# A change to a kernel

A Trainium2 kernel in raw Bass. Each change is traced through the code before it is run; then its result is given, and at the end why.

## The inputs

From the reference program:

~~~python
D_MODEL = 2048
BATCH = 1
SEQ = 256
DEPTH = 1
MIX_WIDTH = D_MODEL
DIFF_WIDTH = MIX_WIDTH // 2
MLA_WIDTH = MIX_WIDTH - DIFF_WIDTH
DIFF_HEAD_DIM = 64
DIFF_V_DIM = 2 * DIFF_HEAD_DIM
DIFF_HEADS = DIFF_WIDTH // DIFF_V_DIM
DIFF_ROT_DIM = DIFF_HEAD_DIM // 4
ROPE_THETA = 500000.0
LAMBDA_INIT_STD = 0.1
MLA_V_DIM = 128
MLA_HEADS = MLA_WIDTH // MLA_V_DIM
MLA_NOPE_DIM = 128
MLA_ROPE_DIM = 64
MLA_ROPE_THETA = 10000.0
Q_LORA_RANK = D_MODEL // 4
KV_LORA_RANK = D_MODEL // 8
D_FF = 4 * D_MODEL
Q_BLOCK = 128
NORM_EPS = 1e-6
N_MOD = 6
DIFF_Q_COLS = DIFF_HEADS * 2 * DIFF_HEAD_DIM
DIFF_K_COLS = DIFF_HEADS * 2 * DIFF_HEAD_DIM
DIFF_V_COLS = DIFF_HEADS * DIFF_V_DIM
IN_COLS = DIFF_Q_COLS + DIFF_K_COLS + DIFF_V_COLS + Q_LORA_RANK + KV_LORA_RANK + MLA_ROPE_DIM
HEAD_DIM = 64
A_Q_HEADS = 12
A_KV_HEADS = 4
A_GROUP = A_Q_HEADS // A_KV_HEADS
WINDOW = 128
BLOCK = 128
B_HEADS = 12
C_HEADS = 4
C_HEAD_DIM = 128
MEM_TOKENS = 256
N_BRANCHES = 3
EPS = 1e-6
def setup_inputs(seed=0):
    out = dict(first_inputs(seed))
    for name, value in second_inputs(seed + 1).items():
        if name != "x":
            out[name + "_2"] = value
    return out
def setup_inputs(seed=0):
    import zlib
    import numpy as np
    out = dict(_drawn_inputs(seed))
    spreads = {}
    factors = {'g_norm_mix': 8.0,
     'lambda_q1': 46.634,
     'lambda_k1': 64.0,
     'lambda_q2': 8.0,
     'lambda_k2': 8.0,
     'g_diff_sub': 7.286,
     'g_q_a': 8.0,
     'g_kv_a': 8.0,
     'g_norm_ffn': 3.498,
     'g_final': 2.795,
     'norm_gain_2': 7.348,
     'mem_norm_gain_2': 8.0,
     'q_gain_a_2': 8.0,
     'k_gain_a_2': 8.0,
     'sinks_a_2': 64.0,
     'q_gain_b_2': 8.0,
     'k_gain_b_2': 8.0,
     'q_gain_c_2': 8.0,
     'k_gain_c_2': 8.0}
    for name, (base, spread) in spreads.items():
        noise = np.random.default_rng([zlib.crc32(name.encode()), seed]).standard_normal(out[name].shape)
        drawn = base * np.exp(spread * noise) if base else spread * noise
        out[name] = __import__('jax').numpy.asarray(drawn.astype(out[name].dtype))
    for name, factor in factors.items():
        out[name] = (out[name] * factor).astype(out[name].dtype)
    return out
~~~

## The kernel

This version passes the check below. Parts that the changes do not touch are left out, as marked.

~~~python
from collections import deque
from contextlib import ExitStack
import numpy as np
import concourse.bass as bass
from concourse import mybir
F32 = mybir.dt.float32
F32R = mybir.dt.float32r
I32 = mybir.dt.int32
ALU = mybir.AluOpType
ACT = mybir.ActivationFunctionType
AX = mybir.AxisListType.X
P = 128
D = 2048
EPS = 1e-6
LAM0 = 0.8 - 0.6 * float(np.exp(-0.0))
NRAW, NSPLIT = 4, 3
# ... lines 17 to 24 left out
class Queue:
    def __init__(self, sem):
        self.sem, self.n, self.items = sem, 0, []
    def put(self, fn, *waits, mark=True):
        flat = []
        for w in waits:
            flat += w if isinstance(w, list) else [w]
        self.items.append((flat, fn, self.sem if mark else None, 1))
        self.n += mark
        return (self.sem, self.n)
# ... lines 35 to 41 left out
    def tok(self):
        return (self.sem, self.n)
    def run(self, eng):
        seen = {}
        for waits, fn, sem, by in self.items:
            for s, v in waits:
                if v > seen.get(id(s), 0):
                    eng.wait_ge(s, v)
                    seen[id(s)] = v
            ins = fn(eng)
            if sem is not None:
                ins.then_inc(sem, by)
class Bank:
    def __init__(self, ap):
        self.ap, self.free, self.busy = ap, [], False
    def release(self, tokens):
        self.free, self.busy = tokens, False
class Lhs:
    def __init__(self, hi, lo, n):
        self.hi, self.lo, self.ready, self.free = hi, lo, [None] * (n // 2), []
# ... lines 62 to 64 left out
def build(nc, ctx, a, out):
    def sb(name, shape, dt=F32, scope=ctx):
        return scope.enter_context(nc.sbuf_tensor(name, shape, dt))
    def sem(name):
        return ctx.enter_context(nc.semaphore(name))
    PE, AC, DV, PO = (Queue(sem(f"s_{n}")) for n in ("pe", "act", "dve", "pool"))
    SP = Queue(None)
    xf_dram = nc.dram_tensor("xf_scratch", (2 * P, D), F32, kind="Internal").ap()
    lhsA = Lhs(sb("lhsA_hi", [P, 16, 256], F32R), sb("lhsA_lo", [P, 16, 256], F32R), 16)
# ... lines 74 to 84 left out
    mkT = sb("mkT", [P, 4, 256])
# ... lines 86 to 95 stand in the diff
    used = [0]
# ... lines 97 to 100 left out
    turn = {}
# ... lines 102 to 126 stand in the diff
    raw_sem = [[sem(f"s_raw{i}"), 0] for i in range(NRAW)]
    raw_free = [[] for _ in range(NRAW)]
    state = dict(load=0, split=0, nsplit=0, unit=0)
    landed, halves, read = {}, {}, {}
    def load_to(i):
        while state["load"] < min(i, len(plan)):
# ... lines 133 to 135 left out
            landed[j] = SP.dma(dst, src.rearrange("(k p) n -> p k n", p=P), raw_sem[j % NRAW], raw_free[j % NRAW])
            state["load"] += 1
    def consume():
        j = state["split"]
        kind, _, n, what = plan[j]
        load_to(j + NRAW)
        src = raw[:, j % NRAW, 0:2 * n]
        if kind == "w":
            s = state["nsplit"]
            hi, lo = whi[:, s % NSPLIT, 0:2 * n], wlo[:, s % NSPLIT, 0:2 * n]
            free = read[s - NSPLIT] if s >= NSPLIT else []
            t_hi = AC.put(lambda e: e.activation(hi, src, ACT.Copy), landed[j], free)
            t_lo = DV.put(lambda e: e.tensor_tensor(lo, src, hi.bitcast(F32), ALU.subtract), landed[j], t_hi, free)
            halves[j] = (s, t_lo)
            raw_free[j % NRAW] = [t_lo]
            state["nsplit"] += 1
        else:
            raw_free[j % NRAW] = [ada_part(src, landed[j], *what)]
        state["split"] += 1
        if sums_due and j >= sums_due[0][0]:
            ada_reduce(*sums_due.popleft()[1])
        load_to(j + 1 + NRAW)
    def consume_to(i):
        while state["split"] < min(i, len(plan)):
            consume()
    def ahead_of(j):
        i = j + 1
        while i < len(plan) and plan[i][0] == "a":
# ... lines 164 to 181 stand in the diff
            pair = i + u["k_off"] // 2
            while lhs.ready[pair] is None:
                pump(1, 3)
            for kk in range(2):
                k = 2 * i + kk
                ka = k + u["k_off"]
# ... lines 188 to 202 left out
        lhs.free = [tok]
# ... lines 204 to 206 left out
    def rsqrt(ss, n, scale, dst, *waits):
        v, y, t = (x[:, 0:n] for x in nwt)
        k = DV.put(lambda e: e.tensor_scalar(v, ss, scale, EPS, ALU.mult, ALU.add), *waits)
# ... lines 210 to 217 left out
    def split_from(bank, n_k, scales, lhs, k0, tok, extra=()):
# ... lines 219 to 230 left out
    def turn_rows(bank, blocks, *waits):
        for i, src in enumerate(blocks):
            o = bank.ap[:, i * P:i * P + P]
            tok = PE.put(lambda e, o=o, s=src: e.transpose(o, s, ident), *waits, bank.free, mark=i == len(blocks) - 1)
        return tok
    def evac2(par, tok, n, dst, *waits, scale=None):
        s0 = 1.0 if scale is None else scale[0]
        t0 = AC.put(lambda e: e.activation(dst[:, 0, :], G[2 * par][:, 0:n], ACT.Copy, scale=s0), tok, *waits)
        if scale is None:
            t1 = DV.put(lambda e: e.tensor_copy(dst[:, 1, :], G[2 * par + 1][:, 0:n]), tok, *waits)
        else:
            t1 = DV.put(lambda e: e.tensor_scalar(dst[:, 1, :], G[2 * par + 1][:, 0:n], scale[1], None, ALU.mult),
                        tok, *waits)
        gfree[par] = [t0, t1]
        return [t0, t1]
    lhs_mem = Lhs(None, None, 16)
    lhs_q, lhs_kv, lhs_f, lhs_yz, lhs_y = (Lhs(None, None, n) for n in (4, 2, 16, 16, 16))
    def mix(us, adas, first=0):
        built = []
        total = sum((k[1] if isinstance(k, tuple) else k) // 2 for *_, k, _ in us)
        at = done = 0
        for w, c0, n, K, lhs in us:
            k_off, K = K if isinstance(K, tuple) else (0, K)
            u = dict(n=n, K=K, lhs=lhs, tiles=[], k_off=k_off)
            for k0 in range(0, K, 2):
                u["tiles"].append(len(plan))
                plan.append(("w", w[(k_off + k0) * P:(k_off + k0 + 2) * P, c0:c0 + n], n, None))
                at += 1
                while done < len(adas) and done * total < len(adas) * at:
                    ada(*adas[done])
                    done += 1
            built.append(u)
        return built
    def parts(cs):
        return [(c, k0) for c in cs for k0 in range(0, 16, 2)]
# ... lines 266 to 277 stand in the diff
                    parts([20, 21, 22, 23]) if g == 0 else [])
# ... lines 279 to 298 left out
    early = ExitStack()
    acc = [Bank(sb(f"acc{i}", [P, 2, 512], F32, early)) for i in range(2)]
    region = sb("region", [P, 11264], F32, early)
    start = ExitStack()
    accs, sums_due = deque(), deque()
    ada_done = {}
# ... lines 305 to 310 left out
        for kk in range(2):
# ... lines 312 to 325 left out
    def ada_token(c):
# ... lines 327 to 342 stand in the diff
                    tok = PE.put(lambda e, i=i, m=m: e.matmul(T.ap[:, m:m + 1], b.ap[:, i, P * m:P * m + P],
# ... lines 344 to 347 left out
            dst, bias = mods[:, c4:c4 + 4], vec[:, c4:c4 + 4]
# ... lines 349 to 354 left out
            else:
# ... lines 356 to 362 stand in the diff
        misc.append(c)
        return q.dma(dst, src, c, *waits)
# ... lines 365 to 382 left out
    T.free = [k]
# ... lines 384 to 393 left out
    k = DV.put(lambda e: e.tensor_tensor(vec[:, V_GG:V_GG + 16], vec[:, V_GG:V_GG + 16], vec[:, V_N2:V_N2 + 16],
# ... lines 395 to 402 stand in the diff
    t_m = load(AC, ms[:, :, :], a["mem_2"][0].rearrange("(t p) d -> p t d", p=P))
    posi = small[:, used[0]:used[0] + 2].bitcast(I32)
    used[0] += 2
# ... lines 406 to 412 stand in the diff
    sink = sm(12)
    t_sink = load(AC, sink, a["sinks_a_2"].to_broadcast([P, 12]))
# ... lines 415 to 421 stand in the diff
        k = DV.put(lambda e, t=t: e.tensor_scalar(ang[:, 40 * t:40 * t + 40], inv, posf[:, t:t + 1], None, ALU.mult),
# ... lines 423 to 446 left out
    ssx, ssm, rx, rm = sm(4), sm(4), sm(2), sm(2)
    consume_to(4)
    for src, ss, tl in ((ms, ssm, t_m), (xs, ssx, t_x)):
        for t in range(2):
            for q in range(2):
                kx = AC.put(lambda e, t=t, q=q, src=src, ss=ss: e.activation(
                    hn_sq.ap[:, :], src[:, t, 1024 * q:1024 * q + 1024], ACT.Square,
# ... lines 454 to 460 stand in the diff
# ... lines 461 to 467 left out
    t_rm = k
    for t in range(2):
# ... lines 470 to 476 stand in the diff
        sq = sq_.ap[:, 0:n * width].rearrange("p (n w) -> p n w", w=width)
# ... lines 478 to 490 left out
    hns = [Bank(sm(32)) for _ in range(2)]
# ... lines 492 to 498 stand in the diff
                                                    b.ap[:, :], ACT.Copy, scale=vec[:, V_KGC:V_KGC + 1]), k, t_vec)
# ... lines 500 to 503 left out
    par, tok = run(u_mem[0])
    r = take(rows)
# ... lines 506 to 512 stand in the diff
    def modulated(j, src, src_tok, sec, ready=None):
# ... lines 514 to 520 stand in the diff
        for i in range(2):
            kk = 2 * j + i
# ... lines 523 to 533 left out
        lhsA.ready[j] = tl
    for j in range(8):
        bg.append(modulated(j, [xs[:, t, (2 * j + i) * P:(2 * j + i + 1) * P] for i in range(2) for t in range(2)],
# ... lines 537 to 555 stand in the diff
            sin = trig[:, t, c0 + half:c0 + 2 * half].rearrange("p (a w) -> p a w", a=1).to_broadcast([P, segs, half])
# ... lines 557 to 564 left out
    def normed(r, ks, n, d0, extra=()):
# ... lines 566 to 573 left out
        for t in range(2):
# ... lines 575 to 580 stand in the diff
    def g_kvlat(r, ks):
        kr = rope(r.ap[:, :, 256:288].rearrange("p t (s w) -> p t s w", s=1),
                  r.ap[:, :, 288:320].rearrange("p t (s w) -> p t s w", s=1), 1, 32, 16, ks)
# ... lines 584 to 598 stand in the diff
            split_from(b, 2, [vec[:, c0 + i:c0 + i + 1] for i in range(2)], lhs, k0, tok, [lhsA.free, t_vec])
    def g_qk(r, ks, dst, h0, scale, name):
        v = r.ap[:, :, 0:512].rearrange("p t (s w) -> p t s w", w=64)
        k = rope(v[:, :, :, 0:8], v[:, :, :, 8:16], 8, 8, 0, ks)
# ... lines 603 to 640 stand in the diff
                    pb.ap[:, i, :], b.ap[:, 256 * t:256 * t + 256], ACT.Exp, bias=m.ap[:, i:i + 1],
# ... lines 642 to 647 left out
        for t in range(2):
            kt = DV.put(lambda e, t=t: e.tensor_scalar(pb.ap[:, 2 + t, :], pb.ap[:, 2 + t, :], s.ap[:, 2 + t:3 + t], None,
                                                       ALU.mult), k)
            kt = DV.put(lambda e, t=t: e.scalar_tensor_tensor(out=pb.ap[:, t, :], in0=pb.ap[:, t, :],
# ... lines 652 to 665 stand in the diff
                    O.ap[:, P * t:P * t + P], pt.ap[:, 256 * i + P * t:256 * i + P * t + P],
# ... lines 667 to 669 left out
        dst = oro[:, :, P * h:P * h + P]
        k = DV.put(lambda e: e.tensor_copy(dst, O.ap[:, 0:256].rearrange("p (t d) -> p t d", t=2)), tok, fence)
        for t in range(2):
# ... lines 673 to 681 stand in the diff
            b = rd[:, 8 * t:8 * t + 8].rearrange("p (h a) -> p h a", a=1).to_broadcast([P, 8, P])
# ... lines 683 to 705 stand in the diff
        km = DV.put(lambda e: e.reduce_max(m.ap[:, 0:2], b.ap[:, :].rearrange("p (a b) -> p a b", a=2), AX),
                    tok, m.free)
        km = DV.put(lambda e: e.tensor_scalar(m.ap[:, 0:2], m.ap[:, 0:2], -scale, None, ALU.mult), km)
# ... lines 709 to 715 left out
# ... lines 716 to 734 stand in the diff
            o = dst[:, t, d0:d0 + dh]
# ... lines 736 to 742 left out
        O.release([k])
# ... lines 744 to 750 stand in the diff
        yield
        split_from(T, 2, [1.0, 1.0], lhsA, 8 + 2 * p, tok)
    def row_unit(u, **kw):
        par, tok = run(u, **kw)
        r = take(rows)
        return r, evac2(par, tok, u["n"], r.ap[:, :, 0:u["n"]], r.free)
    def sum_parts(u, c0, dst, *waits):
        par, tok = u
        gfree[par] = [DV.put(lambda e, t=t: e.tensor_tensor(dst[:, t, :], G[2 * par + t][:, :],
                                                            part[:, t, c0:c0 + 512], ALU.add),
                             tok, t_of["part", c0], *waits) for t in range(2)]
        return gfree[par]
    for i in range(6):
        par, tok = run(u_h0[i], width=3)
# ... lines 765 to 840 stand in the diff
        par, tok = run(u, **kw)
# ... lines 842 to 857 left out
        gfree[par] = fr
        x_tok[j] = toks
    def norm_rows(dst, *waits):
        k = DV.put(lambda e: e.reduce_sum(dst, ssr.rearrange("p (t j) -> p t j", j=4), AX), *waits)
        return rsqrt(dst, 2, 1.0 / D, dst, k)
    for j in range(4):
        add_in(u_out[j], j, gt, True, lambda j=j: ada_token(8 + j))
    drain()
    k = norm_rows(rr1, [t_of["ssr", j] for j in range(4)])
    lhsA.ready = [None] * 8
# ... lines 868 to 870 left out
        kr = [AC.put(lambda e: e.activation(r.ap[:, 0, :], xc[0], ACT.Copy, scale=rr1[:, 0:1]), k_rr, r.free, x_tok[jc]),
              DV.put(lambda e: e.tensor_scalar(r.ap[:, 1, :], xc[1], rr1[:, 1:2], None, ALU.mult), k_rr, r.free,
                     x_tok[jc])]
# ... lines 874 to 878 left out
    for c in range(12, 20):
# ... lines 880 to 891 stand in the diff
# ... lines 892 to 899 left out
# ... lines 900 to 906 stand in the diff
# ... lines 907 to 919 left out
        lhs_f.ready = [None] * 8
# ... lines 921 to 935 left out
    rfin, r2, r2h, rx2 = sm(2), sm(2), sm(2), sm(2)
    drain()
# ... lines 938 to 947 left out
# ... lines 948 to 953 stand in the diff
    mid = ExitStack()
# ... lines 955 to 968 left out
        par, tok = run(u)
# ... lines 970 to 979 left out
        gfree[par] = fr
        t_of["z"] = k
    def unit2(name):
        u = u_2[name]
        par, tok = run(u)
        r = take(rows)
        return r, evac2(par, tok, u["n"], r.ap[:, :, 0:u["n"]], r.free, t_r2, scale=r2s)
# ... lines 987 to 998 stand in the diff
# ... lines 999 to 1023 left out
    def g_c(r, ks, h0, off, also=()):
# ... lines 1025 to 1030 left out
    def forget(r, ks):
# ... lines 1032 to 1034 left out
        kk = DV.put(lambda e: e.tensor_scalar(fe, fl, -1.0, None, ALU.mult), k)
        kk = DV.put(lambda e: e.tensor_tensor(fe, fe, fl, ALU.max), kk)
        kk = AC.put(lambda e: e.activation(fe, fe, ACT.Exp, scale=-1.0), kk)
        kk = AC.put(lambda e: e.activation(fe, fe, ACT.Ln, bias=1.0), kk)
        return k, kk
    def g_f(k, kk):
# ... lines 1041 to 1047 stand in the diff
        yield
# ... lines 1049 to 1055 stand in the diff
        maps = [(0, 128), (128, 256)]
# ... lines 1057 to 1099 left out
        ks = ke
# ... lines 1101 to 1104 left out
        else:
# ... lines 1106 to 1119 stand in the diff
                O.ap[:, 64 * n:64 * n + 64], pt.ap[:, c0:c0 + P], vals[:, i, v0:v0 + 64], start=i == 0,
# ... lines 1121 to 1129 left out
# ... lines 1130 to 1145 stand in the diff
        yield
# ... lines 1147 to 1150 left out
        r, ks = unit2(f"a{i}")
        bg.append(g_a(r, ks, i))
    par, tok = run(u_2["va"])
    t_va = evac2(par, tok, 256, va, t_r2, fence, scale=r2s)
    drain(width=1)
# ... lines 1156 to 1159 left out
    r, ks = unit2("fc")
    drain()
# ... lines 1162 to 1166 left out
    r, ks = unit2("c1")
    bg.append(g_c(r, ks, 2, 0))
    for i in range(2):
        for n, dst, col, nm in (("q", qbT, V_QGB, "qbT"), ("k", kbT, V_KGB, "kbT")):
            r, ks = unit2(f"{n}b{i}")
            bg.append(g_b(r, ks, dst, 3 * i, col, nm))
        par, tok = run(u_2[f"vb{i}"])
        t_vb = evac2(par, tok, 384, vb[:, :, 384 * i:384 * i + 384], t_r2, fence, scale=r2s)
    drain()
# ... lines 1176 to 1179 left out
        par, tok = run(u)
        ks = [AC.put(lambda e, t=t: e.activation(b.ap[:, t, :], G[2 * par + t][:, :], ACT.Tanh, scale=r2h[:, t:t + 1]),
                     tok, b.free, t_r2) for t in range(2)]
        gfree[par] = ks
        b.tok = ks
# ... lines 1185 to 1189 left out
    drain()
    for p in range(3, 8):
        bg.append(turn_z(2 * p))
    drain()
    fence = [PE.tok(), AC.tok(), DV.tok(), PO.tok()]
# ... lines 1195 to 1198 left out
    xo = [Bank(sb(f"xo{i}", [P, 2, 512], F32, late)) for i in range(2)]
# ... lines 1200 to 1206 stand in the diff
            yield
# ... lines 1208 to 1210 left out
        b.tok = PO.dma(b.ap[:, :, :], xf_dram.rearrange("(t p) d -> p t d", p=P)[:, :, 512 * j:512 * j + 512],
                       xcnts[j % 2], b.free, fence)
# ... lines 1213 to 1244 left out
    drain()
    ocnt = [sem("s_out"), 0]
    for j in range(4):
        par, tok = run(u_o2[j])
# ... lines 1249 to 1252 left out
        b.free = [SP.dma(out[0].rearrange("(t p) d -> p t d", p=P)[:, :, 512 * j:512 * j + 512], b.ap[:, :, :], ocnt,
                         [k])]
# ... lines 1255 to 1308 left out
~~~

## The check

Each version is built for the chip and then run in the instruction-level simulator with its race detector on. The run must end, and the outputs must be finite and agree with the reference within bounds. A version can fail by a data race, a semaphore race, a deadlock, NaN or inf, wrong values, a read of memory that it has not written, or a refusal by the build. The simulator fills memory that was never written with NaN and refuses most reads of bytes that still belong to an earlier tile. The race detector takes semaphore waits and drains, with what follows from them, as order. Queue order serves between TensorE's matmuls and transposes, except in the row-tile case below; on another engine it does not order a compute instruction's write after an earlier compute instruction's read, whatever the distance. It also counts as data races, when nothing orders them, two engines on one PSUM bank and 32-partition quadrant, reads included; two matmuls from different row tiles of one tiling mode into one bank and quadrant; and two Pool instructions in which different Q7 cores both read or both write the same 16 partitions, the cores being counted from each operand's start partition. A wait on an engine's compute instruction covers its earlier compute instructions. Most reads of SBUF or PSUM bytes last written under another tensor's name are refused, padding included.

## Change 1, to the kernel above

~~~diff
--- before.py
+++ after.py
@@ -86,10 +86,13 @@
     mv = sb("mv", [P, 2, 512])
     hn_sq = Bank(sb("hn_sq", [P, 1024]))
     trig = sb("trig", [P, 2, 80])
+    SQ = [hn_sq]
     rot = [sb(f"rot{i}", [P, 128]) for i in range(4)]
     G = [ctx.enter_context(nc.psum_tensor(f"g{i}", [P, 512], F32)) for i in range(4)]
     gfree = [[], []]
+    GB = [Bank(g) for g in G]
     S0, S1, T, O = (Bank(ctx.enter_context(nc.psum_tensor(n, [P, 512], F32))) for n in ("pS0", "pS1", "pT", "pO"))
+    SB, TB, OB, SOB = [S0, S1], [T], [O], [S0, S1, O]
     ident = cst[:, C_ID:C_ID + 128]
     ones = cst[:, C_ONE:C_ONE + 128]
     tri = cst[:, C_U:C_U + 256]
@@ -102,25 +105,42 @@
     def nxt(ring):
         turn[id(ring)] = turn.get(id(ring), -1) + 1
         return ring[turn[id(ring)] % len(ring)]
-    def grab(b):
-        if isinstance(b, list):
-            b = nxt(b)
+    def grab(ring):
+        while all(b.busy for b in ring):
+            yield
+        b = nxt(ring)
         while b.busy:
-            yield
+            b = nxt(ring)
         b.busy = True
         return b
+    def grab2(ring):
+        while sum(not b.busy for b in ring) < 2:
+            yield
+        b = yield from grab(ring)
+        c = yield from grab(ring)
+        return b, c
     def idle(ring):
         while True:
             b = nxt(ring)
             if not b.busy:
                 return b
-    def take(b):
-        if isinstance(b, list):
-            b = nxt(b)
+    def take(ring):
+        while all(b.busy for b in ring):
+            pump(1, 4)
+        b = nxt(ring)
         while b.busy:
-            pump(1, 4)
+            b = nxt(ring)
         b.busy = True
         return b
+    def lend():
+        for i, b in enumerate(GB):
+            b.free = list(gfree[i // 2])
+        SB.extend(GB[0:2])
+        TB.append(GB[2])
+        OB.append(GB[3])
+    def give_back():
+        for ring in (SB, TB, OB):
+            ring[:] = [b for b in ring if b not in GB]
     plan = []
     def ada(c, k0):
         plan.append(("a", a["w_ada"][0, k0 * P:(k0 + 2) * P, 512 * c:512 * c + 512], 512, (c, k0)))
@@ -164,18 +184,38 @@
             i += 1
         return i + 1
     bg = deque()
+    started, counts, t_of = set(), {}, {}
     def pump(n=1, width=2):
         for _ in range(n):
-            for g in list(bg)[:width]:
-                if next(g, "end") == "end":
-                    bg.remove(g)
-    def drain(upto=None, width=2):
-        while bg and (upto is None or upto in bg):
+            live = 0
+            for g in list(bg):
+                if live < width or g in started:
+                    started.add(g)
+                    live += 1
+                    if next(g, "end") == "end":
+                        bg.remove(g)
+    def spare():
+        if state["split"] < len(plan) and plan[state["split"]][0] == "a":
+            consume()
+    def drain(width=2):
+        while bg:
             pump(1, width)
+            spare()
+    def mark(name, tok):
+        counts[name] = counts.get(name, 0) + 1
+        t_of[name] = tok
+    def need(name, n):
+        while counts.get(name, 0) < n:
+            yield
     def run(u, steps=1, width=2):
         par = state["unit"] % 2
         state["unit"] += 1
         lhs, n, K = u["lhs"], u["n"], u["K"]
+        for b in GB[2 * par:2 * par + 2]:
+            while b.busy:
+                pump(1, 4)
+            gfree[par] = gfree[par] + b.free
+            b.free = []
         for i, j in enumerate(u["tiles"]):
             consume_to(ahead_of(j))
             s, t_lo = halves[j]
@@ -266,12 +306,15 @@
     w_mkv, w_in, w_out = a["w_mem_kv_2"][0], a["w_in"][0], a["w_out"][0]
     u_mem = mix([(w_mkv, 0, 512, 16, lhs_mem), (w_mkv, 512, 512, 16, lhs_mem)], parts([0, 4, 1, 5]))
     A_ = lhsA
-    u_h0 = mix([(w_in, 512 * i, 512, (0, 8), A_) for i in range(6)], parts([2, 6, 3, 7]))
-    u_in = mix([(w_in, 3072, 512, 16, A_), (w_in, 3584, 320, 16, A_)]
-               + [(w_in, 512 * i, 512, (8, 8), A_) for i in range(6)], parts([12, 16, 13, 17, 14]))
-    u_q = mix([(a["w_q_b"][0], 384 * i, 384, 4, lhs_q) for i in range(4)]
-              + [(a["w_kv_b"][0], 512 * i, 512, 2, lhs_kv) for i in range(4)], parts([18, 15, 19]))
-    u_out = mix([(w_out, 512 * i, 512, 16, A_) for i in range(4)], parts([8, 9, 10, 11]))
+    u_h0 = mix([(w_in, 512 * i, 512, (0, 8), A_) for i in range(5)], parts([2, 6, 3, 7]))
+    u_h0 += mix([(w_in, 2560, 512, (0, 8), A_)], parts([12])[:4])
+    u_in = mix([(w_in, 512 * i, 512, (8, 8), A_) for i in range(6)], parts([12, 16, 13])[4:])
+    u_in += mix([(w_in, 3072, 512, 16, A_), (w_in, 3584, 320, 16, A_)], parts([17]))
+    u_q = mix(sum([[(a["w_q_b"][0], 384 * i, 384, 4, lhs_q), (a["w_kv_b"][0], 512 * i, 512, 2, lhs_kv)]
+                   for i in range(4)], []), parts([14]))
+    for part_ in parts([8, 9, 10, 11]):
+        ada(*part_)
+    u_out = mix([(w_out, 512 * i, 512, 16, A_) for i in range(4)], parts([18, 15, 19]))
     u_f1, u_f2 = [], []
     for g in range(4):
         u_f1 += mix([(a["w_ff1"][0], 512 * (4 * g + i), 512, 16, A_) for i in range(4)],
@@ -327,16 +370,16 @@
         while c not in ada_done:
             ada_reduce(*sums_due.popleft()[1])
         return ada_done[c]
-    gate = {}
+    gate_bias = {}
     def ada_reduce(c, b):
-        take(T)
+        T = take(TB)
         if c // 4 in (2, 5):
             j = c % 4
             for i in range(2):
                 tok = PE.put(lambda e, i=i: e.matmul(T.ap[:, :], ones, b.ap[:, i, :], start=i == 0, stop=i == 1),
                              b.tok, T.free, t_cst)
-            dst = gate["ap"][:, 512 * j:512 * j + 512]
-            ada_done[c] = DV.put(lambda e: e.tensor_tensor(dst, T.ap[:, :], dst, ALU.add), tok, gate["bias"][c // 4])
+            dst = gt[:, 512 * j:512 * j + 512]
+            ada_done[c] = DV.put(lambda e: e.tensor_tensor(dst, T.ap[:, :], dst, ALU.add), tok, gate_bias[c // 4])
         else:
             for m in range(4):
                 for i in range(2):
@@ -356,7 +399,8 @@
                 ada_done[c] = t
         T.release([ada_done[c]])
         b.free = [tok]
-    vrow = region[:, 4096:4352]
+    vrow = region[:, 10240:10496]
+    gt = region[:, 0:2048]
     misc = []
     def load(q, dst, src, *waits):
         c = [sem(f"s_ld{len(misc)}"), 0]
@@ -395,8 +439,8 @@
                                          ALU.mult), k)
     t_vec = DV.put(lambda e: e.tensor_scalar(vec[:, V_QGC:V_QGC + 1], vec[:, V_QGC:V_QGC + 1], 128.0 ** -0.5, None,
                                              ALU.mult), k)
-    xs = region[:, 0:4096].rearrange("p (t d) -> p t d", t=2)
-    ms = region[:, 4864:8960].rearrange("p (t d) -> p t d", t=2)
+    xs = region[:, 6144:10240].rearrange("p (t d) -> p t d", t=2)
+    ms = region[:, 0:4096].rearrange("p (t d) -> p t d", t=2)
     lhs_mem.hi = sb("lhsM_hi", [P, 16, 256], F32R, start)
     lhs_mem.lo = sb("lhsM_lo", [P, 16, 256], F32R, start)
     t_x = load(AC, xs[:, :, :], a["x"][0].rearrange("(t p) d -> p t d", p=P))
@@ -406,7 +450,7 @@
     pcnt = [sem("s_pos"), 0]
     for t in range(2):
         t_pos = AC.dma(posi[:, t:t + 1], a["positions"][0, t * P:t * P + P].rearrange("(p a) -> p a", a=1), pcnt)
-    lamv = region[:, 4352:4608].rearrange("p (a b) -> p a b", a=4)
+    lamv = region[:, 10496:10752].rearrange("p (a b) -> p a b", a=4)
     lcnt = [sem("s_lam"), 0]
     for i, n in enumerate(("lambda_q1", "lambda_k1", "lambda_q2", "lambda_k2")):
         t_lam = AC.dma(lamv[:, i, :], a[n].to_broadcast([P, 64]), lcnt)
@@ -415,7 +459,7 @@
     bfor = sm(12)
     t_bfor = load(AC, bfor, a["b_forget_2"].to_broadcast([P, 12]))
     posf, ang = sm(2), sm(80)
-    red = [region[:, 4608:4688], region[:, 4688:4768]]
+    red = [region[:, 10752:10832], region[:, 10832:10912]]
     inv = cst[:, C_INV:C_INV + 40]
     k = DV.put(lambda e: e.tensor_copy(posf, posi), t_pos)
     for t in range(2):
@@ -454,7 +498,7 @@
                     accum_out=ss[:, 2 * t + q:2 * t + q + 1]), tl, [AC.tok()])
     hn_sq.free = [kx]
     def mem_turned(j):
-        b = yield from grab((S0, S1, O)[j % 3])
+        b = yield from grab(SOB)
         tok = turn_rows(b, [ms[:, t, (2 * j + i) * P:(2 * j + i + 1) * P] for i in range(2) for t in range(2)], t_m, t_cst)
         yield
         split_from(b, 2, [vec[:, V_MN + 2 * j + i:V_MN + 2 * j + i + 1] for i in range(2)], lhs_mem, 2 * j, tok,
@@ -470,7 +514,7 @@
         t_xs = PO.put(lambda e, t=t: e.tensor_scalar(xs[:, t, :], xs[:, t, :], rx[:, t:t + 1], None, ALU.mult), k)
     def heads_norm(r, segs, width, tok, off=0):
         st = yield from grab(hns)
-        sq_ = yield from grab(hn_sq)
+        sq_ = yield from grab(SQ)
         n = 2 * segs
         ss, rr = st.ap[:, 0:n], st.ap[:, 16:16 + n]
         v = r.ap[:, :, off:off + segs * width].rearrange("p t (s w) -> p t s w", w=width)
@@ -492,7 +536,7 @@
     def mem_keys(r, tok):
         yield from heads_norm(r, 4, 128, tok)
         for j in range(2):
-            b = yield from grab((S0, S1)[j])
+            b = yield from grab(SB)
             k = turn_rows(b, [r.ap[:, t, (2 * j + i) * P:(2 * j + i + 1) * P] for i in range(2) for t in range(2)], r.norm)
             yield
             k2 = AC.put(lambda e, b=b, j=j: e.activation(mkT[:, 2 * j:2 * j + 2, :].rearrange("p a b -> p (a b)"),
@@ -506,7 +550,7 @@
     ks = evac2(par, tok, 512, r.ap, t_rm, r.free, scale=(rm[:, 0:1], rm[:, 1:2]))
     bg.append(mem_keys(r, ks))
     par, tok = run(u_mem[1])
-    t_mv = evac2(par, tok, 512, mv, t_rm, scale=(rm[:, 0:1], rm[:, 1:2]))
+    t_of["mv"] = evac2(par, tok, 512, mv, t_rm, scale=(rm[:, 0:1], rm[:, 1:2]))
     consume_to(state["split"] + 1)
     for c in (0, 4, 1, 5):
         ada_token(c)
@@ -514,7 +558,7 @@
         cs = [4 * sec + (sec // 2) * 4 + j // 2, 4 * sec + (sec // 2) * 4 + 4 + j // 2]
         while any(c not in ada_done for c in cs):
             yield
-        b = yield from grab((S0, S1, O)[j % 3])
+        b = yield from grab(SOB)
         tok = turn_rows(b, src, src_tok)
         yield
         tm = yield from grab(tmps)
@@ -537,19 +581,20 @@
                             [t_xs], 0))
     fence = [PE.tok(), AC.tok(), DV.tok(), PO.tok()]
     start.close()
-    region2 = sb("region2", [P, 8192], F32, early)
-    part = region[:, 4864:11008].rearrange("p (t d) -> p t d", t=2)
+    att = ExitStack()
+    region2 = sb("region2", [P, 8192], F32, att)
+    part = region[:, 0:6144].rearrange("p (t d) -> p t d", t=2)
+    oro = region[:, 2048:6144].rearrange("p (t d) -> p t d", t=2)
+    vm = region[:, 6144:8192].rearrange("p (t d) -> p t d", t=2)
+    qnT = region[:, 8192:10240].rearrange("p (h q) -> p h q", h=8)
+    qrT = region[:, 10240:11264].rearrange("p (h q) -> p h q", h=4)
     qT, kT = (region2[:, 2048 * i:2048 * i + 2048].rearrange("p (h q) -> p h q", h=8) for i in range(2))
     dv = region2[:, 4096:6144].rearrange("p (t d) -> p t d", t=2)
-    krT = region2[:, 6144:6400]
-    lat = region2[:, 6400:7936].rearrange("p (t d) -> p t d", t=2)
-    qnT, knT = (region[:, 2048 * i:2048 * i + 2048].rearrange("p (h q) -> p h q", h=8) for i in range(2))
-    vm = region[:, 4096:6144].rearrange("p (t d) -> p t d", t=2)
-    oro = region[:, 6144:10240].rearrange("p (t d) -> p t d", t=2)
-    qrT = region[:, 10240:11264].rearrange("p (h q) -> p h q", h=4)
+    lat = region2[:, 6144:7680].rearrange("p (t d) -> p t d", t=2)
+    knT = region2[:, 6144:8192].rearrange("p (h q) -> p h q", h=8)
+    krT = hn_sq.ap[:, 0:256]
     lhs_q.hi, lhs_q.lo = lhsA.hi[:, 8:12, :], lhsA.lo[:, 8:12, :]
     lhs_kv.hi, lhs_kv.lo = lhsA.hi[:, 12:14, :], lhsA.lo[:, 12:14, :]
-    t_of = {}
     def rope(x1, x2, segs, half, c0, tok):
         for t in range(2):
             cos = trig[:, t, c0:c0 + half].rearrange("p (a w) -> p a w", a=1).to_broadcast([P, segs, half])
@@ -575,6 +620,7 @@
             k = DV.put(lambda e, t=t: e.tensor_scalar(lat[:, t, d0:d0 + n], r.ap[:, t, 0:n], rq[:, t:t + 1], None,
                                                       ALU.mult), k, fence)
         t_of["lat", d0] = k
+        mark("lat", k)
     def g_lat(r, ks):
         yield from normed(r, ks, 512, 0)
         r.release([t_of["lat", 0]])
@@ -584,15 +630,15 @@
         kr = PO.put(lambda e: e.tensor_copy(r.ap[:, :, 320:384], r.ap[:, :, 256:320]), kr)
         yield from normed(r, ks, 256, 512)
         yield
-        yield from grab(S1)
-        tok = turn_rows(S1, [r.ap[:, t, 256:384] for t in range(2)], kr)
-        yield
-        t_of["krT"] = AC.put(lambda e: e.activation(krT[:, :], S1.ap[:, 0:256], ACT.Copy), tok, fence)
-        S1.release([t_of["krT"]])
+        b = yield from grab(SB)
+        tok = turn_rows(b, [r.ap[:, t, 256:384] for t in range(2)], kr)
+        yield
+        mark("krT", AC.put(lambda e: e.activation(krT, b.ap[:, 0:256], ACT.Copy), tok, hn_sq.free))
+        b.release([t_of["krT"]])
         r.release([tok, t_of["lat", 512]])
     def latents_turned():
-        for p, b in enumerate((S0, S1, T)):
-            take(b)
+        for p in range(3):
+            b = take(SB)
             lhs, c0, k0 = (lhs_q, V_QA + 2 * p, 2 * p) if p < 2 else (lhs_kv, V_KVA, 0)
             tok = turn_rows(b, [lat[:, t, (2 * p + i) * P:(2 * p + i + 1) * P] for i in range(2) for t in range(2)],
                             t_of["lat", 0], t_of["lat", 512])
@@ -603,38 +649,37 @@
         yield
         yield
         for p in range(2):
-            b = yield from grab((S0, S1)[p])
+            b = yield from grab(SB)
             tok = turn_rows(b, [r.ap[:, t, (2 * p + i) * P:(2 * p + i + 1) * P] for i in range(2) for t in range(2)], k)
             yield
             o = dst[:, h0 + 2 * p:h0 + 2 * p + 2, :].rearrange("p a b -> p (a b)")
             kk = AC.put(lambda e, o=o, b=b: e.activation(o, b.ap[:, :], ACT.Copy, scale=scale), tok, fence)
             b.release([kk])
-            t_of[name] = kk
+            mark(name, kk)
         r.release([tok])
     mx = [sm(4) for _ in range(4)]
     sums = [sm(4) for _ in range(4)]
     mxb = [Bank(x) for x in mx]
     smb = [Bank(x) for x in sums]
     def diff_head(h):
-        yield from grab(S0)
-        yield from grab(S1)
+        yield from need("qT", 4)
+        yield from need("kT", 4)
+        yield from need("dv", 2)
+        bs = yield from grab2(SB)
         m = yield from grab(mxb)
         s = yield from grab(smb)
-        for c in range(2):
-            b = (S0, S1)[c]
+        for c, b in enumerate(bs):
             for t in range(2):
                 tok = PE.put(lambda e, c=c, t=t, b=b: e.matmul(
                     b.ap[:, 256 * t:256 * t + 256], qT[64 * c:64 * c + 64, h, t * P:t * P + P],
                     kT[64 * c:64 * c + 64, h, :], start=True, stop=True), b.free, t_of["qT"], t_of["kT"])
         yield
-        for c in range(2):
-            b = (S0, S1)[c]
-            km = DV.put(lambda e, c=c, b=b: e.reduce_max(m.ap[:, 2 * c:2 * c + 2],
-                                                         b.ap[:, :].rearrange("p (a b) -> p a b", a=2), AX), tok, m.free)
-        km = DV.put(lambda e: e.tensor_scalar(m.ap, m.ap, -1.0, None, ALU.mult), km)
         pb = yield from grab(probs)
-        for c in range(2):
-            b = (S0, S1)[c]
+        for c, b in enumerate(bs):
+            mc = m.ap[:, 2 * c:2 * c + 2]
+            km = DV.put(lambda e, mc=mc, b=b: e.reduce_max(mc, b.ap[:, :].rearrange("p (a b) -> p a b", a=2), AX),
+                        tok, m.free)
+            km = DV.put(lambda e, mc=mc: e.tensor_scalar(mc, mc, -1.0, None, ALU.mult), km)
             for t in range(2):
                 i = 2 * c + t
                 ke = AC.put(lambda e, i=i, b=b, t=t: e.activation(
@@ -652,14 +697,14 @@
                                                               scalar=s.ap[:, t:t + 1], in1=pb.ap[:, 2 + t, :],
                                                               op0=ALU.mult, op1=ALU.add), kt)
         s.release([kt])
-        yield from grab(T)
+        T = yield from grab(TB)
         tok = turn_rows(T, [pb.ap[:, t, P * i:P * i + P] for i in range(2) for t in range(2)], kt)
         pb.release([tok])
         pt = yield from grab(pts)
         yield
         k = AC.put(lambda e: e.activation(pt.ap[:, :], T.ap[:, :], ACT.Copy), tok, pt.free)
         T.release([k])
-        yield from grab(O)
+        O = yield from grab(OB)
         for t in range(2):
             for i in range(2):
                 tok = PE.put(lambda e, t=t, i=i: e.matmul(
@@ -673,9 +718,10 @@
             ka = AC.put(lambda e, t=t: e.activation(O.ap[:, 256 + P * t:384 + P * t], O.ap[:, P * t:P * t + P], ACT.Square,
                                                     accum_out=ssd[:, 8 * t + h:8 * t + h + 1]), tok, k)
         O.release([ka])
-        t_of["ssd"] = ka
+        mark("ssd", ka)
     ssd, rd = sm(16), sm(16)
     def diff_end():
+        yield from need("ssd", 8)
         k = rsqrt(ssd, 16, 1.0 / 128, rd, t_of["ssd"])
         v = oro[:, :, 0:1024].rearrange("p t (h d) -> p t h d", d=P)
         for t in range(2):
@@ -683,23 +729,25 @@
             k = DV.put(lambda e, t=t, b=b: e.tensor_tensor(v[:, t], v[:, t], b, ALU.mult), k)
             yield
         for p in range(4):
-            yield from grab(T)
+            T = yield from grab(TB)
             tok = turn_rows(T, [oro[:, t, (2 * p + i) * P:(2 * p + i + 1) * P] for i in range(2) for t in range(2)], k)
             yield
             split_from(T, 2, [vec[:, V_SUB:V_SUB + 1]] * 2, lhsA, 2 * p, tok)
             yield
     def mla_head(h):
-        b = yield from grab((S0, S1)[h % 2])
+        for name in (("qn", h // 2), ("vm", h // 2), "krT"):
+            yield from need(name, 1)
+        b = yield from grab(SB)
         o = 64 * (h % 2)
         for t in range(2):
             PE.put(lambda e, t=t: e.matmul(b.ap[:, 256 * t:256 * t + 256], qnT[:, h, t * P:t * P + P], knT[:, h, :],
-                                           start=True, stop=False), b.free, t_of["qn"], t_of["kn"], mark=False)
+                                           start=True, stop=False), b.free, t_of["qn", h // 2], t_of["kn", h // 2], mark=False)
             tok = PE.put(lambda e, t=t: e.matmul(b.ap[:, 256 * t:256 * t + 256],
                                                  qrT[o:o + 64, h // 2, t * P:t * P + P], krT[o:o + 64, :],
                                                  start=False, stop=True), t_of["krT"])
         yield
-        yield from softmax_pv(b, tok, (192 ** -0.5), vm, P * h, P, t_of["vm"], oro, 1024 + P * h)
-    def softmax_pv(b, tok, scale, vals, v0, dh, v_tok, dst, d0, fold=None):
+        yield from softmax_pv(b, tok, (192 ** -0.5), vm, P * h, P, ("vm", h // 2), oro, 1024 + P * h)
+    def softmax_pv(b, tok, scale, vals, v0, dh, v_name, dst, d0, fold=None):
         m = yield from grab(mxb)
         s = yield from grab(smb)
         pb = yield from grab(probs)
@@ -716,19 +764,19 @@
         kr = DV.put(lambda e: e.reciprocal(s.ap[:, 0:2], s.ap[:, 0:2]), ke)
         if fold:
             kr = DV.put(lambda e: e.tensor_tensor(s.ap[:, 0:2], s.ap[:, 0:2], fold, ALU.mult), kr)
-        yield from grab(T)
+        T = yield from grab(TB)
         tok = turn_rows(T, [pb.ap[:, t, P * i:P * i + P] for i in range(2) for t in range(2)], ke)
         pb.release([tok])
         pt = yield from grab(pts)
         yield
         k = AC.put(lambda e: e.activation(pt.ap[:, :], T.ap[:, :], ACT.Copy), tok, pt.free)
         T.release([k])
-        yield from grab(O)
+        O = yield from grab(OB)
         for t in range(2):
             for i in range(2):
                 tok = PE.put(lambda e, t=t, i=i: e.matmul(
                     O.ap[:, dh * t:dh * t + dh], pt.ap[:, 256 * i + P * t:256 * i + P * t + P],
-                    vals[:, i, v0:v0 + dh], start=i == 0, stop=i == 1), k, O.free, v_tok)
+                    vals[:, i, v0:v0 + dh], start=i == 0, stop=i == 1), k, O.free, t_of[v_name])
         pt.release([tok])
         yield
         for t in range(2):
@@ -744,7 +792,9 @@
         s.release([k])
         t_of[id(dst), d0] = k
     def mla_end(p):
-        yield from grab(T)
+        while any((id(oro), 1024 + P * h) not in t_of for h in (2 * p, 2 * p + 1)):
+            yield
+        T = yield from grab(TB)
         w = [t_of[id(oro), 1024 + P * h] for h in (2 * p, 2 * p + 1)]
         tok = turn_rows(T, [oro[:, t, 1024 + (2 * p + i) * P:1024 + (2 * p + i + 1) * P] for i in range(2) for t in range(2)],
                         w)
@@ -765,76 +815,84 @@
         t_of["part", 512 * i] = evac2(par, tok, 512, part[:, :, 512 * i:512 * i + 512], fence)
     for c in (2, 6, 3, 7):
         ada_token(c)
-    r, ks = row_unit(u_in[0], width=3)
-    bg.append(g_lat(r, ks))
-    r, ks = row_unit(u_in[1])
-    bg.append(g_kvlat(r, ks))
     for i in range(4):
-        got = run(u_in[2 + i], width=2)
+        got = run(u_in[i])
         r = take(rows)
         ks = sum_parts(got, 512 * i, r.ap, r.free)
         bg.append(g_qk(r, ks, qT if i < 2 else kT, 4 * (i % 2), 0.125 if i < 2 else 1.0, "qT" if i < 2 else "kT"))
     for i in range(2):
-        t_of["dv"] = sum_parts(run(u_in[6 + i], width=2), 2048 + 512 * i, dv[:, :, 512 * i:512 * i + 512], fence)
-    drain(width=2)
+        mark("dv", sum_parts(run(u_in[4 + i]), 2048 + 512 * i, dv[:, :, 512 * i:512 * i + 512], fence))
     fence = [PE.tok(), AC.tok(), DV.tok(), PO.tok()]
+    gate_bias[2] = load(PO, gt[:, :], a["b_ada"][0:1, 2 * D:3 * D].to_broadcast([P, D]), fence)
+    for h in range(8):
+        bg.append(diff_head(h))
+    r, ks = row_unit(u_in[6], width=3)
+    bg.appendleft(g_lat(r, ks))
+    r, ks = row_unit(u_in[7], width=3)
+    bg.appendleft(g_kvlat(r, ks))
+    lhsA.ready = [None] * 8
+    while counts.get("lat", 0) < 2:
+        pump(1, 4)
+        spare()
     latents_turned()
     def g_q(r, ks, i):
         v = r.ap[:, :, 0:384].rearrange("p t (s w) -> p t s w", w=192)
         k = rope(v[:, :, :, 128:160], v[:, :, :, 160:192], 2, 32, 16, ks)
-        yield from grab(T)
+        T = yield from grab(TB)
         tok = turn_rows(T, [r.ap[:, t, 192 * j:192 * j + P] for j in range(2) for t in range(2)], ks)
         yield
-        t_of["qn"] = DV.put(lambda e: e.tensor_copy(qnT[:, 2 * i:2 * i + 2, :].rearrange("p a b -> p (a b)"), T.ap[:, :]),
+        kq = DV.put(lambda e: e.tensor_copy(qnT[:, 2 * i:2 * i + 2, :].rearrange("p a b -> p (a b)"), T.ap[:, :]),
                             tok, fence)
-        T.release([t_of["qn"]])
+        T.release([kq])
         kc = PO.put(lambda e: e.tensor_copy(r.ap[:, :, 384:448], r.ap[:, :, 128:192]), k)
         kc = PO.put(lambda e: e.tensor_copy(r.ap[:, :, 448:512], r.ap[:, :, 320:384]), k)
-        yield from grab(T)
-        tok = turn_rows(T, [r.ap[:, t, 384:512] for t in range(2)], kc)
-        yield
-        t_of["qn"] = DV.put(lambda e: e.tensor_copy(qrT[:, i, :], T.ap[:, 0:256]), tok, fence)
-        T.release([t_of["qn"]])
+        T2 = yield from grab(TB)
+        tok = turn_rows(T2, [r.ap[:, t, 384:512] for t in range(2)], kc)
+        yield
+        kq = DV.put(lambda e: e.tensor_copy(qrT[:, i, :], T2.ap[:, 0:256]), tok, fence)
+        T2.release([kq])
+        mark(("qn", i), kq)
         r.release([tok])
     def g_kv(r, ks, i):
         for j in range(2):
             kv_ = PO.put(lambda e, j=j: e.tensor_copy(vm[:, :, 256 * i + P * j:256 * i + P * j + P],
                                                       r.ap[:, :, 256 * j + P:256 * j + 2 * P]), ks, fence)
-        t_of["vm"] = kv_
-        yield from grab(T)
+        T = yield from grab(TB)
         tok = turn_rows(T, [r.ap[:, t, 256 * j:256 * j + P] for j in range(2) for t in range(2)], ks)
         yield
-        t_of["kn"] = DV.put(lambda e: e.tensor_copy(knT[:, 2 * i:2 * i + 2, :].rearrange("p a b -> p (a b)"), T.ap[:, :]),
+        kn = DV.put(lambda e: e.tensor_copy(knT[:, 2 * i:2 * i + 2, :].rearrange("p a b -> p (a b)"), T.ap[:, :]),
                             tok, fence)
-        T.release([t_of["kn"]])
+        T.release([kn])
+        mark(("kn", i), kn)
+        mark(("vm", i), kv_)
         r.release([tok, kv_])
-    heads = deque(diff_head(h) for h in range(8))
-    for i in range(8):
-        r, ks = row_unit(u_q[i], steps=2, width=3)
-        bg.appendleft(g_q(r, ks, i) if i < 4 else g_kv(r, ks, i - 4))
-        bg.append(heads.popleft())
-    drain(width=3)
-    bg.append(diff_end())
-    for h in range(8):
-        bg.append(mla_head(h))
-        if h % 2:
-            drain(width=3)
-            bg.append(mla_end(h // 2))
-    drain(width=3)
+    for i in range(4):
+        r, ks = row_unit(u_q[2 * i], steps=2, width=4)
+        bg.appendleft(g_q(r, ks, i))
+        r, ks = row_unit(u_q[2 * i + 1], steps=2, width=4)
+        bg.appendleft(g_kv(r, ks, i))
+        bg.append(mla_head(2 * i))
+        bg.append(mla_head(2 * i + 1))
+        if i == 1:
+            bg.append(diff_end())
+    for p in range(4):
+        bg.append(mla_end(p))
+    lend()
+    while len(bg) > 4:
+        pump(1, 6)
+        spare()
+    consume_to(u_out[0]["tiles"][0])
+    give_back()
+    drain(width=4)
     fence = [PE.tok(), AC.tok(), DV.tok(), PO.tok()]
-    early.close()
+    att.close()
     ffs = ExitStack()
-    acc[:] = [Bank(sb(f"accf{i}", [P, 2, 512], F32, ffs)) for i in range(2)]
-    for b in acc:
-        b.free = fence
-    xr = sb("xr", [P, 2, D], F32, ffs)
-    gt = sb("gt", [P, D], F32, ffs)
-    gfin = sb("gfin", [P, D], F32, ffs)
     lhs_f.hi, lhs_f.lo = sb("lhsF_hi", [P, 16, 256], F32R, ffs), sb("lhsF_lo", [P, 16, 256], F32R, ffs)
+    xr = region[:, 2048:6144].rearrange("p (t d) -> p t d", t=2)
+    gfin = region[:, 6144:8192]
+    hn_sq.free = fence
     t_xr = load(PO, xr[:, :, :], a["x"][0].rearrange("(t p) d -> p t d", p=P), fence)
-    gate["ap"] = gt
-    gate["bias"] = {2: load(PO, gt[:, :], a["b_ada"][0:1, 2 * D:3 * D].to_broadcast([P, D]), fence)}
-    t_gfin = load(PO, gfin[:, :], a["g_final"].rearrange("(a d) -> a d", a=1).to_broadcast([P, D]), fence)
+    t_gfin = load(PO, gfin, a["g_final"].rearrange("(a d) -> a d", a=1).to_broadcast([P, D]), fence)
     ssr, rr1 = sm(8), sm(2)
     x_tok = [[t_xr] for _ in range(4)]
     def add_in(u, j, g, stats, g_tok, **kw):
@@ -880,12 +938,12 @@
         ada_token(c)
     for jc in range(4):
         bg.append(chunk(jc))
-    gate["bias"][5] = load(PO, gt[:, :], a["b_ada"][0:1, 5 * D:6 * D].to_broadcast([P, D]), [DV.tok()])
+    gate_bias[5] = load(PO, gt[:, :], a["b_ada"][0:1, 5 * D:6 * D].to_broadcast([P, D]), [DV.tok()])
     ssg = sm(8)
     def final_chunk(j):
         for p in range(2):
             k0 = 4 * j + 2 * p
-            b = yield from grab((S0, S1, O)[(2 * j + p) % 3])
+            b = yield from grab(SOB)
             tok = turn_rows(b, [xr[:, t, (k0 + i) * P:(k0 + i + 1) * P] for i in range(2) for t in range(2)], x_tok[j])
             yield
             split_from(b, 2, [vec[:, V_GG + k0 + i:V_GG + k0 + i + 1] for i in range(2)], lhsA, k0, tok)
@@ -900,7 +958,7 @@
         hn_sq.free = [t_of["ssg"]]
     def relu2(r, ks, i):
         for p in range(2):
-            b = yield from grab((S0, S1, O)[(2 * i + p) % 3])
+            b = yield from grab(SOB)
             tok = turn_rows(b, [r.ap[:, t, (2 * p + q) * P:(2 * p + q + 1) * P] for q in range(2) for t in range(2)], ks)
             yield
             tm = yield from grab(tmps)
@@ -948,6 +1006,7 @@
     t_xf = PO.dma(xf_dram.rearrange("(t p) d -> p t d", p=P), xr[:, :, :], xcnt, kf)
     fence = [PE.tok(), AC.tok(), DV.tok(), PO.tok(), t_xf]
     ffs.close()
+    early.close()
     late = ExitStack()
     yz_hi = sb("yz_hi", [P, 16, 256], F32R, late)
     yz_lo = sb("yz_lo", [P, 16, 256], F32R, late)
@@ -987,12 +1046,12 @@
     def turn_to(blocks, dsts, cols, names, *waits):
         for i in range(0, len(dsts), 2):
             nb = min(2, len(dsts) - i)
-            yield from grab(T)
+            T = yield from grab(TB)
             tok = turn_rows(T, [b for bl in blocks[i:i + nb] for b in bl], *waits)
             t_of["turned"] = tok
             yield
             for q in range(nb):
-                k = DV.put(lambda e, q=q, i=i: e.tensor_scalar(dsts[i + q], T.ap[:, 256 * q:256 * q + 256], cols[i + q],
+                k = DV.put(lambda e, q=q, i=i, T=T: e.tensor_scalar(dsts[i + q], T.ap[:, 256 * q:256 * q + 256], cols[i + q],
                                                                None, ALU.mult), tok, t_vec, fence)
                 t_of[names[i + q]] = k
             T.release([k])
@@ -1041,7 +1100,7 @@
         k = DV.put(lambda e: e.tensor_scalar(fl, fl, 0.0, None, ALU.min), k)
         k = DV.put(lambda e: e.tensor_tensor(fl, fl, fe, ALU.subtract), k, kk)
         t_of["nl"] = DV.put(lambda e: e.tensor_scalar(ncol, fl, -1.0, None, ALU.mult), k)
-        yield from grab(T)
+        T = yield from grab(TB)
         PE.put(lambda e: e.matmul(T.ap[:, 0:12], tri[:, 0:128], fl[:, 0:12], start=True, stop=True), k, T.free, mark=False)
         PE.put(lambda e: e.matmul(T.ap[:, 12:24], ones, fl[:, 0:12], start=True, stop=False), mark=False)
         tok = PE.put(lambda e: e.matmul(T.ap[:, 12:24], tri[:, 0:128], fl[:, 12:24], start=False, stop=True))
@@ -1049,7 +1108,7 @@
         t_of["cq"] = DV.put(lambda e: e.tensor_copy(cq, T.ap[:, 0:24]), tok)
         T.release([t_of["cq"]])
     def causal_head(h, qt, kt, kv, vals, v_tok, z0, kind):
-        b = yield from grab((S0, S1)[h % 2])
+        b = yield from grab(SB)
         m = yield from grab(mxb)
         s = yield from grab(smb)
         p0 = 64 * (h % 2)
@@ -1106,14 +1165,14 @@
             m.release([ke])
         kr = DV.put(lambda e: e.reciprocal(s.ap[:, 0:2], s.ap[:, 0:2]), ks)
         kr = DV.put(lambda e: e.tensor_tensor(s.ap[:, 0:2], s.ap[:, 0:2], r2h, ALU.mult), kr, t_r2)
-        yield from grab(T)
+        T = yield from grab(TB)
         tok = turn_rows(T, [sc[:, i * P:i * P + P] for i in range(3)], ke)
         pb.release([tok])
         pt = yield from grab(pts)
         yield
         k = AC.put(lambda e: e.activation(pt.ap[:, 0:384], T.ap[:, 0:384], ACT.Copy), tok, pt.free)
         T.release([k])
-        yield from grab(O)
+        O = yield from grab(OB)
         v0 = 64 * (h // 3 if kind == "a" else h)
         for n, i, c0 in ((0, 0, 0), (1, 0, 128), (1, 1, 256)):
             tok = PE.put(lambda e, n=n, i=i, c0=c0: e.matmul(
@@ -1130,16 +1189,16 @@
         s.release([k])
         t_of["zz", z0 + 64 * h] = k
     def mem_head(h):
-        b = yield from grab((S0, S1)[h % 2])
+        b = yield from grab(SB)
         for t in range(2):
             tok = PE.put(lambda e, t=t: e.matmul(b.ap[:, 256 * t:256 * t + 256], qcT[:, h, t * P:t * P + P], mkT[:, h, :],
                                                  start=True, stop=True), b.free, t_of["qcT"], ready_c["mkT"])
         yield
-        yield from softmax_pv(b, tok, 1.0, mv, P * h, P, t_mv, z, 1536 + P * h, fold=r2h)
+        yield from softmax_pv(b, tok, 1.0, mv, P * h, P, "mv", z, 1536 + P * h, fold=r2h)
         t_of["zz", 1536 + P * h] = t_of[id(z), 1536 + P * h]
     def turn_z(k0):
         w = [v for q, v in t_of.items() if isinstance(q, tuple) and q[0] == "zz" and P * k0 <= q[1] < P * k0 + 2 * P]
-        yield from grab(T)
+        T = yield from grab(TB)
         tok = turn_rows(T, [z[:, t, (k0 + i) * P:(k0 + i + 1) * P] for i in range(2) for t in range(2)], w)
         yield
         split_from(T, 2, [1.0, 1.0], yz, k0, tok, fence)
@@ -1200,7 +1259,7 @@
     xcnts = [[sem(f"s_xo{i}"), 0] for i in range(2)]
     def turn_y(y, ks, j):
         for p in range(2):
-            b = yield from grab((S0, S1)[p])
+            b = yield from grab(SB)
             tok = turn_rows(b, [y.ap[:, t, (2 * p + i) * P:(2 * p + i + 1) * P] for i in range(2) for t in range(2)], ks)
             yield
             split_from(b, 2, [0.5, 0.5], lhs_y, 4 * j + 2 * p, tok, fence)
~~~

### Trace

**Step 1. Hunks, in order.**
- `SQ`, `GB`, `SB`, `TB`, `OB`, `SOB`: rings over the same eight PSUM banks.
- `grab`, `grab2`, `take` become ring-based. `lend`/`give_back` put G0–G3 into the rings and remove them.
- `pump` always advances started generators. `spare`, `mark`, `need` are new, and `run` waits for `GB` banks.
- The plan is reordered: six second-half units first, the latent units after, `u_q` alternating, columns 8–11 after `u_q`.
- `ada_reduce` takes T from `TB`; `gt` becomes `region[:, 0:2048]`.
- `region` is re-laid; `region2` moves to `att`; `krT` becomes `hn_sq.ap[:, 0:256]`; `knT` lies over `lat`.
- `diff_head`, `mla_head`, `g_q`, `g_kv` and the ends use per-index tokens.
- The driver overlaps heads with units. `xr` and `gfin` move into `region`; `early` closes after `ffs`.

**Step 2. Rings.** `grab` yields while all are busy, then steps `nxt` to a free one, so its inner loop ends. `grab2` checks for two free banks and takes both with no yield between. `SOB` holds the same Bank objects as `SB` and `OB`, so a busy flag is shared.

**Step 3. Late binding.** Queue functions run later, so a rebound T or b would be seen by older lambdas. In `g_q` two banks are taken, and the second is `T2`. `turn_to` loops and adds `T=T`. `diff_head` keeps `b=b` and `mc=mc`. `diff_end` loops over T but passes it only to functions, and `turn_rows` binds `o=o`. `mla_head`, `g_kv`, `softmax_pv` and `ada_reduce` bind once per call. No stale name is found.

**Step 4. Region timeline, in columns.** `ms` 0–4096, `xs` 6144–10240, `vrow` 10240–10496, `lamv` to 10752, `red` to 10912; total 11264.
- `part` 0–6144 is written over `ms` with `fence` taken after both memory units, whose matmuls needed every `mem_turned`. Covered.
- `oro` 2048–6144 and `gt` 0–2048 go over `part`. The last reads are the DVE adds in `sum_parts`, and the next line is `fence = [PE.tok(), AC.tok(), DV.tok(), PO.tok()]`. The gt load and the `diff_head` copy wait on it. Do MLA writes into `oro` also follow? Their PE product waits on `t_of["qn", h // 2]`, a later DVE token, so yes.
- `vm` 6144–8192 and `qnT` to 10240 go over `xs`. The transposes of `xs` precede that same fence, because `u_in[0..5]` need pairs 4–7.
- `qrT` 10240–11264 goes over the start vectors, also after the fence.

**Step 5. `region2`.** `lat` is 6144–7680 and `knT` 6144–8192. The fence predates the latent transposes, so does it fail to cover them? The `knT` copy also waits on `tok`, a PE transpose put after `latents_turned()`. By the check a wait on an engine's compute instruction covers its earlier compute instructions, so the reads of `lat` are covered. `krT` has left `region2`, so the overlay meets nothing else.

**Step 6. `krT` in `hn_sq`.** The ACT copy waits `tok, hn_sq.free`. `mem_keys` is the earlier user through `SQ` and sits early in `bg`. Could `normed` scribble there afterwards? Its middle is left out. It cannot grab the Bank itself, since `grab` now iterates its argument. If it uses the buffer directly, `g_lat` starts during `run` of `u_in[7]`, before `g_kvlat` exists, and `g_kvlat` runs its own `normed` before the copy. The printed order leaves `krT` the last writer until `hn_sq.free = fence` after the drain. The tensor name is the same, so no foreign-name read occurs.

**Step 7. lhsA reuse.** Latents fill chunks 8–13, waiting `lhsA.free` from `u_in[7]`. `diff_end` fills 0–7 only. `mla_end(p)` fills 8–15, including chunks `u_q` reads. Those generators are appended after the loop over all `u_q`, so their transpose token lies behind every `u_q` matmul. `lhsA.ready` is reset before these writers and set by them before `u_out`.

**Step 8. Plan order.** Column 12 is split as `[:4]` then `[4:]`: k0 0–6, then 8–14, continuous. `u_h0` has 20 tiles for 32 parts, then 4 for 4. On the last `u_q` tile `ahead_of` passes the 32 parts of columns 8–11 and the first `u_out` tile; `gate_bias[2]` was set long before. The split slot for tile s+1 needs `read[s-2]`, already put. Could `spare` reach a reduction for 20–23 before `gate_bias[5]`? `u_f1` of group 0 has 32 tiles and 32 parts, alternating, so `spare` eats one part and stops at a "w".

**Step 9. `diff_head`.** Two banks, c=0 on row tile 0 into the first, c=1 on row tile 64 into the second. No bank gets two row tiles without `b.free` between. The PSUM page requires distinct banks for concurrent row tiles, and that holds. DVE now reduces the second bank while ACT exponentiates the first; the PSUM page of the Trainium skill names collisions per bank and quadrant, so different banks are clean. Within a bank the exponential follows `km`. `m` columns 0:2 and 2:4 are disjoint, and each first write waits `m.free`. The bank releases are in left-out lines.

**Step 10. Tokens.** `qT` is marked twice by each of two `g_qk`: 4, matching `need("qT", 4)`; likewise `kT`. `dv` is marked 2. `ssd` is marked once per head: 8. `lat` is marked 2. `kn` is marked before `vm`, so needing `vm` suffices. `"mv"` is set in `t_of`, defined beside `bg`. The `turn_z` filter tests `q[0] == "zz"`, so the new tuple keys pass harmlessly.

**Step 11. Lending.** `lend` copies `gfree[i // 2]`, the evacuations of the last two units, into each bank's `free`. No `run` occurs while lent. After `give_back` holders keep their Bank, and `drain(width=4)` finishes them. `run` then waits on `busy` and adds `b.free` to `gfree[par]`. First trip `par` 0 adds G0/G1, next G2/G3. The wait on `gfree` in `run` is left out but unchanged.

**Step 12. Build deadlock.** Heads take SB, then m, s, probs; SB and m go back after the exponentials. Then T, pts, O. A T holder may wait for pts, whose holder waits only for O, whose holder needs nothing. `diff_end` and `mla_end` wait before taking T, behind their producers in `bg`. `g_q`/`g_kv` go in by `appendleft`, so waiting heads cannot deny them a start. No cycle.

**Step 13. Space and closing order.** `region` 45056 B, `acc` 8192 B, then `att` 32768 B or `lhs_f` 32768 B: 86016 B, equal to the old attention peak. Close order is start, att, ffs, early: nested. `lhs_f` writes follow PE transposes put after the `att` fence. `xr` and `gfin` loads wait `fence`; the store `t_xf` is in the fence before `early.close()`.

**Step 14. Weighing.** No printed line gives a fault. The riskiest access is the `knT` write over `lat`, closed by `tok` from a PE transpose behind the latent ones. Second is `krT` in `hn_sq`, where left-out lines of `normed` remain a small doubt. The forecast is that the version passes.

Verdict before the run: it passes the check (chance of passing: 76 in 100).

### Result

The version passed the check.

## Why change 1 passed

A near version failed with a data race:

~~~text
RaceCondition: Single-core race (core 0)
READ(region) without proper synchronization with prior op WRITE(region) which is Pool instruction #136, but this READ is only synchronized with Pool instructions through #135.
Prior Instruction I-10068 :  PL TensorCopy wait:S[s_dve]>=701 out=[dt.float32@region_set+6912:[[11264, 128], [1024, 2], [1, 128]]] in=[dt.float32@row2_set+128:[[1024, 128], [512, 2], [1, 128]]]  update:S[s_pool]++1
[cut]
~~~

From that version to this one:

~~~diff
--- before.py
+++ after.py
@@ -736,16 +736,16 @@
             yield
     def mla_head(h):
-        for name, n in (("qn", h // 2 + 1), ("kn", h // 2 + 1), ("krT", 1)):
-            yield from need(name, n)
+        for name in (("qn", h // 2), ("vm", h // 2), "krT"):
+            yield from need(name, 1)
         b = yield from grab(SB)
         o = 64 * (h % 2)
         for t in range(2):
             PE.put(lambda e, t=t: e.matmul(b.ap[:, 256 * t:256 * t + 256], qnT[:, h, t * P:t * P + P], knT[:, h, :],
-                                           start=True, stop=False), b.free, t_of["qn"], t_of["kn"], mark=False)
+                                           start=True, stop=False), b.free, t_of["qn", h // 2], t_of["kn", h // 2], mark=False)
             tok = PE.put(lambda e, t=t: e.matmul(b.ap[:, 256 * t:256 * t + 256],
                                                  qrT[o:o + 64, h // 2, t * P:t * P + P], krT[o:o + 64, :],
                                                  start=False, stop=True), t_of["krT"])
         yield
-        yield from softmax_pv(b, tok, (192 ** -0.5), vm, P * h, P, "vm", oro, 1024 + P * h)
+        yield from softmax_pv(b, tok, (192 ** -0.5), vm, P * h, P, ("vm", h // 2), oro, 1024 + P * h)
     def softmax_pv(b, tok, scale, vals, v0, dh, v_name, dst, d0, fold=None):
         m = yield from grab(mxb)
@@ -852,5 +852,5 @@
         kq = DV.put(lambda e: e.tensor_copy(qrT[:, i, :], T2.ap[:, 0:256]), tok, fence)
         T2.release([kq])
-        mark("qn", kq)
+        mark(("qn", i), kq)
         r.release([tok])
     def g_kv(r, ks, i):
@@ -864,6 +864,6 @@
                             tok, fence)
         T.release([kn])
-        mark("kn", kn)
-        mark("vm", kv_)
+        mark(("kn", i), kn)
+        mark(("vm", i), kv_)
         r.release([tok, kv_])
     for i in range(4):
@@ -879,5 +879,5 @@
         bg.append(mla_end(p))
     lend()
-    while counts.get("vm", 0) < 4 or len(bg) > 4:
+    while len(bg) > 4:
         pump(1, 6)
         spare()
~~~

The easiest place to break is value readiness in the MLA heads, which now start while later `g_kv` generators are still running. The rule, from the code: a Queue token covers only Pool instructions up to its own number, so a head needs its own pair's token or a later one.

`mark` overwrites `t_of[name]`. The near version used one name, `mark("vm", kv_)`, and passed `"vm"` to `softmax_pv`. Its `need` counted `g_kv` generators that had finished; it did not ask which token was stored last. `g_kv` generators enter by `appendleft` and share `TB`, so pair 3 can mark before an older pair, whose lower token then stays.

The message fits. The write starts at `region` column 6912 = 6144 + 768, which is `vm` for i=3, j=0, head 6. The read waited only through Pool #135; the write is #136. Likely the read is head 6's P·V matmul; the message does not name it.

Now `mark(("vm", i), kv_)` and `("vm", h // 2)` tie head 6 to pair 3. `kn` is marked in the same step, just before. The old kernel set `t_of["vm"]` straight after the Pool puts and drained before any `mla_head`.

On a chip. No chip run of this version is shown, and a pass in the simulator leaves that open.

The trace in hindsight. The forecast was right. Step 1 is false in two places, neither of which touches the forecast: `SQ` is a ring over `hn_sq`, an SBUF buffer and not a PSUM bank, and `diff_head` and `diff_end` use counts with shared names (`t_of["qT"]`, `t_of["ssd"]`), not per-index tokens. Step 10 decides it, but only half: "so needing `vm` suffices" is true, yet it never asked whether two `g_kv` could finish out of order and leave an older token, which is what the keyed names prevent. Step 12 mentions `appendleft` only for deadlock. Step 14 ranked `knT` over `lat` as riskiest instead.

Steps 6, 9 and 11 rested partly on left-out lines: the middle of `normed`, the bank releases and the `gfree` wait in `run`. The pass settles the `krT` doubt for the checker. Recounted: region offsets to 10912, tile counts 20 and 32, and 86016 bytes all hold.

To carry over. When phases that a drain once separated are made to overlap, check that each consumer waits on its own producer's token or a later one of that queue: a count of finished producers plus one shared, overwritten token can fail if they finish out of order and the token, like `kv_`, was taken before a yield that precedes the mark.
